# A change to a kernel

A Trainium2 kernel in Tile. Each change is traced through the code before it is run; then its result is given, and at the end why.

## The inputs

From the reference program:

~~~python
D_MODEL = 1024
BATCH = 1
SEQ = 256
DEPTH = 1
POOL_GROUPS = 4
POOL_WINDOWS = (2, 4, 8, 16)
POOL_GROUP_W = 128
POOL_W = POOL_GROUPS * POOL_GROUP_W
POOL_OUT_GROUP_W = D_MODEL // POOL_GROUPS
ATTN_HEADS = 16
HEAD_DIM = 64
ATTN_W = ATTN_HEADS * HEAD_DIM
Q_BLOCK = 128
N_BRANCH = 2
IN_W = POOL_W + 3 * ATTN_W + ATTN_HEADS + N_BRANCH * D_MODEL
PEER_HEADS = 8
N_KEYS = 128
N_EXPERTS = N_KEYS * N_KEYS
PEER_HALF = 128
PEER_KEY_DIM = 2 * PEER_HALF
PEER_TOPK = 16
TOK_CHUNK = 128
N_MOD = 6
EPS = 1e-6
NEG_INF = -1e30
DEPTH_2 = 2
N_A_LAYERS = DEPTH_2 // 2
N_B_LAYERS = DEPTH_2 - N_A_LAYERS
D_FF = 2816
RWKV_HEAD = 64
RWKV_HEADS = D_MODEL // RWKV_HEAD
LORA_DECAY = 64
LORA_AAA = 64
LORA_GATE = 160
RWKV_LN_EPS = 64e-5
N_SHIFT_MIX = 6
DIFF_HEAD = 64
DIFF_HEADS = D_MODEL // (2 * DIFF_HEAD)
DIFF_V_HEAD = 2 * DIFF_HEAD
NORM_EPS = 1e-6
SUBLN_EPS = 1e-5
_drawn_inputs = setup_inputs
def setup_inputs(seed=0):
    out = dict(first_inputs(seed))
    for name, value in second_inputs(seed + 1).items():
        if name != "x":
            out[name + "_2"] = value
    return out
def setup_inputs(seed=0):
    import zlib
    import numpy as np
    out = dict(_drawn_inputs(seed))
    spreads = {}
    factors = {'norm1_g': 3.675,
     'pool_scale': 4.824,
     'norm2_g': 8.656,
     'ffn_norm_2': 3.25,
     'mix_norm_2': 4.357,
     'rwkv_w1_2': 7.176,
     'rwkv_w2_2': 6.918,
     'rwkv_a0_2': 4.648,
     'rwkv_k_k_2': 64.0,
     'rwkv_k_a_2': 8.0,
     'rwkv_ln_g_2': 64.0,
     'rwkv_ln_b_2': 64.0,
     'kv_norm_2': 44.414,
     'k_norm_2': 52.389,
     'diff_q_norm_2': 64.0,
     'diff_subln_2': 64.0,
     'diff_lambda_2': 3.587}
    for name, (base, spread) in spreads.items():
        noise = np.random.default_rng([zlib.crc32(name.encode()), seed]).standard_normal(out[name].shape)
        drawn = base * np.exp(spread * noise) if base else spread * noise
        out[name] = __import__('jax').numpy.asarray(drawn.astype(out[name].dtype))
    for name, factor in factors.items():
        out[name] = (out[name] * factor).astype(out[name].dtype)
    return out
~~~

## The kernel

This version passes the check below. Parts that the changes do not touch are left out, as marked.

~~~python
import itertools
from contextlib import ExitStack
import numpy as np
import concourse.bass as bass
import concourse.tile as tile
from concourse import mybir
F32 = mybir.dt.float32
F32R = mybir.dt.float32r
BF16 = mybir.dt.bfloat16
F16 = mybir.dt.float16
U32 = mybir.dt.uint32
AF = mybir.ActivationFunctionType
ALU = mybir.AluOpType
AX = mybir.AxisListType
PSUM = bass.MemoryType.PSUM
T = 256
EO="l0 k1 k0 l1 r0 w0|K0 K1 R1 R0 P0 P1 P2 P3"
OS="iissiissisiissiisisisss"
RB={"i0": "C", "i1": "DE", "l0": "C", "l1": "DE", "c0": "C", "c1": "DE", "o": "AAB", "t": "AAB", "fv": "AAB", "fc": "C", "fg": "AAB", "f0": "C", "f1": "DE", "bo": "AAB", "p": "DE", "kq": "DE", "w": "C"}
OA="viiviviilitlitttiiicviLTcLcccTTccTccc"
OB="cocooocccfccfccOffcOOOFFppppFFqqrr"
KS=5
ASD=(0,2,4)
# ... lines 24 to 29 stand in the diff
NF = 2816
KF = NF // 128
def chained(*gens):
    for g in gens:
        yield from g
def weave(*gens):
    live = list(gens)
    while live:
        live = [g for g in live if next(g, live) is not live]
class Builder:
    def __init__(self, tc, ctx, a):
        self.tc, self.nc, self.ctx, self.a = tc, tc.nc, ctx, a
        self.uid = 0
        self.turn, self.banks = {}, BANKS
        self.const = ctx.enter_context(tc.tile_pool(name="const", bufs=1))
        self.slabs = ctx.enter_context(tc.tile_pool(name="slabs", bufs=1))
        self.ps = ctx.enter_context(tc.tile_pool(name="ps", bufs=1, space=PSUM))
        self.small = ctx.enter_context(tc.tile_pool(name="small", bufs=1))
        self.xs = ctx.enter_context(tc.tile_pool(name="xs", bufs=1))
        self.xpool = ctx.enter_context(tc.tile_pool(name="xres", bufs=1))
    def nm(self, s):
        self.uid += 1
        return f"{s}_{self.uid}"
    def bank(self, kind="g"):
        n = self.turn[kind] = self.turn.get(kind, -1) + 1
        tag = self.banks[kind][n % len(self.banks[kind])]
        return self.ps.tile([128, 512], F32, tag=tag, bufs=BANK_BUFS[tag], name=self.nm("bk" + tag))
# ... lines 57 to 61 left out
    def setup(self):
# ... lines 63 to 65 left out
        self.ident = self.load_const("ident")
        self.blk = self.load_const("blk")
        mask = self.load_const("mask")
        self.identb = self.const.tile([128, 128], BF16, name="identb")
        self.maskb = self.const.tile([128, 128], BF16, name="maskb")
        nc.vector.tensor_copy(self.identb, self.ident)
        nc.vector.tensor_copy(self.maskb, mask)
    def v(self, name, c):
        return self.vec[:, VEC[name], c:c + 1]
    def slab(self, src, n=1024, lo_eng=None):
# ... lines 76 to 80 left out
        nc.scalar.activation(hi[:, :n], raw[:, :n], AF.Copy)
        (lo_eng or nc.vector).tensor_tensor(lo[:, :n], raw[:, :n], hi[:, :n], op=ALU.subtract)
        return hi, lo
    def forget_slab(self):
# ... lines 85 to 91 left out
        nc.scalar.activation(v(hi), r, AF.Copy)
        nc.gpsimd.tensor_tensor(v(lo), r, v(hi), op=ALU.subtract)
        return hi, lo
    def mm3(self, out, slab, k0, kn, m, xh, xl, first, last, fresh=False):
        nc = self.nc
        hi, lo = slab
        h = hi[:, :kn * m].rearrange("p (k m) -> p k m", k=kn)
        l = lo[:, :kn * m].rearrange("p (k m) -> p k m", k=kn)
        order = [(w, x, i) for i in range(kn) for w, x in ((h, xh), (h, xl))] + [(l, xh, i) for i in range(kn)]
        if fresh:
            order = [(w, x, i) for w, x in ((h, xh), (l, xh), (h, xl)) for i in range(kn)]
        for n, (w, x, i) in enumerate(order):
            nc.tensor.matmul(out, w[:, i], x[k0 + i], start=first and n == 0, stop=last and n == 3 * kn - 1)
    def split(self, hi, lo, src):
        self.nc.scalar.activation(hi, src, AF.Copy)
        self.nc.vector.tensor_tensor(lo, src, hi, op=ALU.subtract)
    def lnexp(self, after):
        with self.tc.issue_after(after.ins):
# ... lines 110 to 115 left out
    def rsqrt(self, v, s):
# ... lines 117 to 119 left out
        for _ in range(2):
# ... lines 121 to 132 left out
    def progressive(self, pool, x, after):
        nc, ps, sq = self.nc, self.bank("s"), []
        self.lnexp(after)
        def squares(j):
            sq.append(pool.tile([128, 2, T], F32, tag="sqp", bufs=2, name=self.nm("sq")))
# ... lines 138 to 144 left out
    def sumsq_acc(self, pool, x, gname=None):
        nc, n = self.nc, 2 if gname else 1
        acc = []
        for c in range(NC):
# ... lines 149 to 154 left out
            else:
                acc.append(t)
# ... lines 157 to 164 left out
    def xsplit(self, x, gname, pool=None):
        nc = self.nc
        hs, ls = self.xtiles(pool)
        for c, (h, l) in enumerate(zip(hs, ls)):
            g = self.v(gname, c) if isinstance(gname, str) else gname[:, c:c + 1]
            nc.scalar.activation(h, x[:, c], AF.Copy, scale=g)
            nc.vector.scalar_tensor_tensor(l, x[:, c], g, h, op0=ALU.mult, op1=ALU.subtract)
        return hs, ls
    def ffn(self, x, i, final=None, shared=None, sums=False):
        nc, tc = self.nc, self.tc
        with tc.tile_pool(name=f"ffn{i}", bufs=1) as pool:
# ... lines 176 to 196 left out
            for j in range(KF // 2):
                banks = []
                for gu in range(2):
# ... lines 200 to 203 left out
                    banks.append(bk[:, :].rearrange("p (e t) -> p e t", e=2))
# ... lines 205 to 209 left out
                nc.vector.tensor_tensor(g, banks[0], rb, op=ALU.mult)
                last = nc.scalar.activation(g, g, AF.Silu)
                nc.vector.tensor_tensor(u, banks[1], rb, op=ALU.mult)
# ... lines 213 to 222 left out
            for mp in range(NC // 2):
                bk = self.bank("g")
                for e in range(2):
                    m = 2 * mp + e
                    o = bk[:, e * T:(e + 1) * T]
                    for k0 in range(0, KF, 8):
                        kn = min(8, KF - k0)
                        s = self.slab(w_out[m, :, k0:k0 + kn].rearrange("p k m -> p (k m)"), kn * 128)
                        self.mm3(o, s, k0, kn, 128, hh, hl, k0 == 0, k0 + kn == KF)
# ... lines 232 to 243 left out
    def mod_block(self, e, aside=False):
# ... lines 245 to 247 left out
        if aside:
            nc.gpsimd.tensor_tensor(raw, raw, self.cb, op=ALU.mult)
            nc.scalar.activation(raw, raw, AF.Copy, accum_out=self.mod[:, e:e + 1])
# ... lines 251 to 259 left out
    def modulated(self, pool, x, rstd, wsc, wsh):
        nc = self.nc
        hs, ls = self.xtiles()
        for c, (h, l) in enumerate(zip(hs, ls)):
# ... lines 264 to 271 left out
        bk = self.bank("g")
        for e in range(2):
            self.mm3(bk[:, e * T:(e + 1) * T], self.slab(src[b + e], lo_eng=lo_eng), 0, NC, 128, xh, xl, True, True)
        return bk[:, :].rearrange("p (e t) -> p e t", e=2)
    def tm_block(self, src, b, xh, xl):
        nc = self.nc
        bk = self.bank("g")
        for half in range(2):
            hi, lo = self.slab(src[b, half])
            h = hi[:, :].rearrange("p (k m) -> p k m", k=4)
            l = lo[:, :].rearrange("p (k m) -> p k m", k=4)
            for tt in range(2):
                o = bk[:, tt * 256:(tt + 1) * 256]
                for i in range(4):
                    k = half * 4 + i
                    xht, xlt = xh[k][:, tt * 128:(tt + 1) * 128], xl[k][:, tt * 128:(tt + 1) * 128]
                    nc.tensor.matmul(o, xht, h[:, i], start=k == 0 and tt == 0, stop=False)
                    nc.tensor.matmul(o, xlt, h[:, i], start=False, stop=False)
                    nc.tensor.matmul(o, xht, l[:, i], start=False, stop=k == 7 and tt == 1)
        return bk[:, :].rearrange("p (e t) -> p e t", e=2)
    def softmax_rows(self, pool, bk, n, w, rec_tag):
        nc = self.nc
        mx = pool.tile([128, 4], F32, tag="mx", bufs=4, name=self.nm("mx"))
        sm = pool.tile([128, 4], F32, tag="sm", bufs=4, name=self.nm("sm"))
        P = pool.tile([128, 2 * w], F32, tag="P" + rec_tag, bufs=2, name=self.nm("P"))
        Pv = P[:, :].rearrange("p (n w) -> p n w", n=n)
        nc.vector.tensor_reduce(mx[:, :n], bk, axis=AX.X, op=ALU.max)
        nc.vector.tensor_scalar(mx[:, :n], mx[:, :n], -1.0, None, op0=ALU.mult)
        for i in range(n):
# ... lines 301 to 306 stand in the diff
        self.gain = self.small.tile([128, NC], F32, name="gain")
        with tc.tile_pool(name="front", bufs=1) as pool:
            self.cb = pool.tile([128, D], F32, name="cb")
            nc.scalar.dma_start(self.cb[:1], a["c"])
            self.ones2 = self.const.tile([128, T], F32, name="ones")
            self.ones = self.ones2[:, :128]
            nc.vector.memset(self.ones2, 1.0)
            for i in range(2):
                bk = self.bank("s")
                nc.tensor.matmul(bk, self.ones[:1], self.cb[:1, 512 * i:512 * i + 512], start=True, stop=True)
                nc.scalar.activation(self.cb[:, 512 * i:512 * i + 512], bk, AF.Copy)
            self.vec = self.load_const("vecs")
            x = self.new_x()
            for c in range(NC):
                nc.scalar.dma_start(x[:, c], a["xT"][:, c])
            self.setup()
            wpool = pool.tile([128, 4, 256], F32, name="wpool")
            icnt = pool.tile([128, 4, T], F32, name="icnt")
            fcon = pool.tile([128, 7 + 16], F32, name="fcon")
            rstd = self.rstd_from(pool, self.sumsq(pool, x), D, 1e-6)
            for c in range(NC):
# ... lines 328 to 345 left out
            def mod(n):
                for _ in range(n):
# ... lines 348 to 360 left out
            nc.vector.tensor_scalar(fz, f, fcon[:, 6:7], None, op0=ALU.add)
            nc.scalar.activation(fa, fz, AF.Abs)
            nc.scalar.activation(fa, fa, AF.Exp, scale=-1.0)
            fl = nc.scalar.activation(fa, fa, AF.Ln, bias=self.one_col)
            nc.vector.scalar_tensor_tensor(fa, fz, 0.0, fa, op0=ALU.min, op1=ALU.subtract)
            nc.vector.tensor_tensor_scan(F, self.ones2, fa, 0.0, op0=ALU.mult, op1=ALU.add)
            Fh = pool.tile([128, T], F32R, name="Fh")
            Fl = pool.tile([128, T], F32R, name="Fl")
            self.split(Fh, Fl, F)
            FA = pool.tile([128, T], F32R, name="FA")
            FB0 = pool.tile([128, T], F32, name="FB0")
            nc.vector.tensor_scalar(fz, Fh, fcon[:, 0:1], fcon[:, 2:3], op0=ALU.mult, op1=ALU.add)
            nc.vector.scalar_tensor_tensor(FA, Fl, fcon[:, 1:2], fz, op0=ALU.mult, op1=ALU.add)
            nc.vector.tensor_scalar(fa, Fh, fcon[:, 3:4], fcon[:, 5:6], op0=ALU.mult, op1=ALU.add)
            nc.vector.scalar_tensor_tensor(FB0, Fl, fcon[:, 4:5], fa, op0=ALU.mult, op1=ALU.add)
            with tc.issue_after(fl.ins):
                nc.scalar.dma_start(wpool, a["w_pool"])
                nc.scalar.dma_start(icnt, a["icnt"])
            for j in range(4):
                bk = pair(28, j)
                with tc.issue_after(fl.ins):
# ... lines 382 to 387 stand in the diff
                v = pool.tile([128, 2, 256], F32, tag="v", bufs=2, name=self.nm("v"))
                nc.scalar.activation(kk, pair(12, m), AF.Copy)
                mod(1)
                nc.scalar.activation(q, pair(4, m), AF.Copy, scale=0.125)
                mod(1)
                nc.scalar.activation(v, self.tm_block(a["w_v"], m, xh, xl), AF.Copy)
                mod(2)
                return kk, q, v
            def attend(m, kk, q, v):
                FB = pool.tile([128, 4, T], F32R, tag="FB", bufs=2, name=self.nm("FB"))
# ... lines 398 to 439 stand in the diff
                y[2 * m], y[2 * m + 1] = t[:, 0], t[:, 1]
            kqv = project(0)
            for m in range(4):
                attend(m, *kqv)
                if m < 3:
                    kqv = project(m + 1)
            u = pool.tile([128, 4, T + 16], F32, name="u")
            u2 = pool.tile([128, 4, T + 16], F32, name="u2")
            pooled = pool.tile([128, 4, T], F32, name="pooled")
            nc.gpsimd.memset(u[:, :, :16], 0.0)
            nc.gpsimd.memset(u2[:, :, :16], 0.0)
            for j in range(2):
                bk = pair(0, j)
                nc.scalar.activation(u[:, 2 * j:2 * j + 2, 16:], bk, AF.Copy)
                nc.scalar.activation(pooled[:, 2 * j:2 * j + 2], bk, AF.Copy)
            src, dst = u, u2
            for s in range(4):
                d = 1 << s
                nc.vector.tensor_tensor(dst[:, s:, 16:], src[:, s:, 16:], src[:, s:, 16 - d:16 - d + T], op=ALU.add)
                t = pool.tile([128, T], F32, tag="pw", bufs=2, name=self.nm("pw"))
# ... lines 460 to 465 stand in the diff
                bk = self.bank("s")
                for e in range(2):
                    c = 2 * g + e
                    nc.tensor.matmul(bk[:, e * T:(e + 1) * T], wpool[:, g, e * 128:(e + 1) * 128], pooled[:, g],
                                     start=True, stop=True)
                    t = pool.tile([128, T], F32, tag="yt", bufs=3, name=self.nm("yt"))
                    nc.vector.scalar_tensor_tensor(t, bk[:, e * T:(e + 1) * T], self.v("pool_scale", c), sga[:, c],
                                                   op0=ALU.mult, op1=ALU.mult)
                    nc.vector.tensor_tensor(t, t, y[c], op=ALU.add)
                    h = pool.tile([128, T], F32R, tag=f"yh{c}", name=self.nm("yh"))
                    l = pool.tile([128, T], F32R, tag=f"yl{c}", name=self.nm("yl"))
                    self.split(h, l, t)
                    yh.append(h)
                    yl.append(l)
            mod(6 * NC)
            nc.vector.tensor_tensor(self.gain, self.vec[:, VEC["final_g"]], self.vec[:, VEC["ffn_norm0"]], op=ALU.mult)
            squares, total = self.progressive(pool, x, last)
            for j in range(4):
                if j:
                    bk = self.fm_pair(a["w_out"], 2 * j, yh, yl)
                else:
                    bk = self.bank("g")
                    slabs = [self.slab(a["w_out"][e]) for e in range(2)]
                    for k0, kn in ((0, KS), (KS, NC - KS)):
                        for e in range(2):
                            self.mm3(bk[:, e * T:(e + 1) * T], [t[:, k0 * 128:] for t in slabs[e]], k0, kn, 128, yh, yl,
# ... lines 492 to 502 left out
    def mm3_steps(self, out, slab, xh, xl, n=6):
# ... lines 504 to 506 left out
        for j, (w, x, i) in enumerate(order):
# ... lines 508 to 510 left out
    def peer(self, x, ss):
        nc, tc, a = self.nc, self.tc, self.a
        NI = 128
        HALF, QT = 64, 32
        TB = 16
        EXP_AT, SEL_AT = 13, 20
        self.banks, self.turn = PEER_BANKS, {}
        with tc.tile_pool(name="peer", bufs=1) as pool:
# ... lines 519 to 524 left out
            A = [None] * 4
            def quarter(q, p=pool, bufs=2):
                A[q] = p.tile([128, QT, T], F32, tag="A", bufs=bufs, name=self.nm("A"))
            def expert(n):
                o = 2 * n % QT
                return A[2 * n // QT][:, o:o + 2]
# ... lines 531 to 537 left out
            def u_run(lo, hi, lo_eng=None):
                for _ in chained(*(u_pair(n, lo_eng) for n in range(lo, hi))):
# ... lines 540 to 542 left out
            with tc.tile_pool(name="topk", bufs=1) as tp:
# ... lines 544 to 546 left out
                with tc.issue_after(self.modulate_end):
# ... lines 548 to 554 left out
                for j in range(8):
                    q = tp.tile([128, 2, T], F32, tag="q", bufs=2, name=self.nm("q"))
                    bk = self.fm_pair(a["w_query"], 2 * j, hh, hl, nc.gpsimd)
                    nc.scalar.activation(q, bk, AF.Copy)
# ... lines 559 to 564 left out
                    nc.scalar.activation(sc[:, :, 2 * j:2 * j + 2],
                                         b2[:, :].rearrange("p (t e n) -> p t e n", t=2, e=2), AF.Copy)
# ... lines 567 to 573 left out
                with tc.issue_after(self.modulate_end):
# ... lines 575 to 604 left out
                for r, p in ((0, af), (1, bf)):
                    o = tp.tile([128, 16, 16], F32, name=f"sel{r}")
                    for tt in range(2):
                        th = slice(8 * tt, 8 * tt + 8)
# ... lines 609 to 615 left out
                    sel.append(o)
                u_run(0, EXP_AT, nc.gpsimd)
                with tc.issue_after(u_pair.act.ins):
# ... lines 619 to 624 left out
                for src, dst, sc_ in ((sel[0], i1T, 1.0), (sel[1], i2T, 1.0), (ge, gT, 32768.0)):
                    bk = self.bank("s")
                    with tc.issue_after(u_pair.mm.ins):
                        for tt in range(2):
                            nc.tensor.transpose(bk[:, tt * 128:(tt + 1) * 128],
                                                src[:, 8 * tt:8 * tt + 8].rearrange("p h j -> p (h j)"), self.ident)
# ... lines 631 to 635 left out
            with tc.tile_pool(name="gate", bufs=1) as gpool:
                def gate(r):
                    for tb in range(T // TB):
                        ts = slice(tb * TB, (tb + 1) * TB)
                        hs = slice(tb * TB // 2, (tb + 1) * TB // 2)
# ... lines 641 to 651 left out
                        for h in range(0, TB, 8):
# ... lines 653 to 660 left out
                            for q in range(2):
                                w = A[2 * r + q][:, :, tb * TB + h:tb * TB + h + 8]
                                g = bk[:, :].rearrange("p (t i) -> p i t", t=8)[:, QT * q:QT * q + QT]
                                nc.vector.scalar_tensor_tensor(w, g, 1.0 / 32768.0, w, op0=ALU.mult, op1=ALU.mult)
                def v_pair(n):
# ... lines 666 to 682 left out
                    else:
                        for e in range(2):
                            for p, t in enumerate(terms(e)):
# ... lines 686 to 692 left out
                acc = [self.bank("s") for _ in range(4)]
                for _ in chained(*(v_pair(n) for n in range(q))):
# ... lines 695 to 698 left out
                for _ in chained(*(v_pair(n) for n in range(2 * q, 4 * q))):
# ... lines 700 to 705 left out
        self.banks, self.turn = BANKS, {}
# ... lines 707 to 726 left out
    def rwkv(self, x, ss):
        nc, tc, a = self.nc, self.tc, self.a
        self.banks = {**BANKS, **RB}
        LC = float(np.exp(-0.5))
        with tc.tile_pool(name="rwkv", bufs=1) as pool:
# ... lines 732 to 754 left out
            def mix(i, slots, first=False):
                hh, ll = (fmv(b8(s, F32R)) for s in slots)
                hs, ls = [], []
                for c in range(NC):
# ... lines 759 to 765 left out
                    if first:
                        nc.vector.scalar_tensor_tensor(H[:, c], x[:, c], self.v("mix_norm0", c), rstd,
                                                       op0=ALU.mult, op1=ALU.mult)
                        nc.scalar.activation(t, H[:, c], AF.Copy, scale=nmu[:, c:c + 1])
# ... lines 770 to 772 left out
                    nc.scalar.activation(hh[:, c], t, AF.Copy)
                    nc.gpsimd.tensor_tensor(ll[:, c], t, hh[:, c], op=ALU.subtract)
                    hs.append(hh[:, c])
                    ls.append(ll[:, c])
# ... lines 777 to 790 left out
            for g in range(4):
                cs = slice(2 * g, 2 * g + 2)
# ... lines 793 to 797 left out
            def kpair(j):
                bk = self.fm_pair(a["rk_k"], 2 * j, *xk)
                nc.scalar.activation(k[:, 2 * j:2 * j + 2], bk, AF.Copy)
# ... lines 801 to 803 left out
            def la():
                st["ta"] = lora1(a["rk_a1"], 64, mix(4, (9, 10)), AF.Copy, "ta")
            def w2a2():
                tw, ta = st["tw"], st["ta"]
                w2, a2 = wide(a["rk_w2"], 64), wide(a["rk_a2"], 64)
                for c in range(NC):
                    bk = self.bank("w")
                    cs = slice(c * 128, (c + 1) * 128)
# ... lines 812 to 815 left out
                pre = self.lnexp(last).ins
                st["pre"] = pre
# ... lines 818 to 823 left out
            pre, xr = st["pre"], st["xr"]
# ... lines 825 to 828 left out
            def keys(g):
                cs = slice(2 * g, 2 * g + 2)
                L, kk, sq, rv, rs = (t2(n) for n in ("acegi", "bdfhj", "fghij")[min(g, 2)])
                P, kr, ic = sw[:, cs], k[:, cs], sa[:, cs]
# ... lines 833 to 837 left out
                with tc.issue_after(pre):
                    for e in range(2):
                        nc.scalar.activation(kk[:, e], kr[:, e], AF.Copy, scale=self.v("rk_kk", 2 * g + e))
                    for e in range(2):
                        nc.vector.tensor_tensor_scan(L[:, e], rmask, P[:, e], 0.0, op0=ALU.mult, op1=ALU.add)
                        nc.gpsimd.tensor_scalar(t_[:, e], chunks(ic[:, e]), -1.0, self.v("rk_ka", 2 * g + e),
                                                op0=ALU.add, op1=ALU.mult)
                    self.rsq_block(kk, 0.0, 1.0, sq, rv, rs, mx=1e-24, kind="kq")
                    nc.vector.tensor_tensor(a_, ch(L[:, :]), ch(P), op=ALU.subtract)
                    nc.scalar.activation(P, L, AF.Exp, scale=-LC)
                    nc.scalar.activation(L, L, AF.Exp, scale=LC)
                    nc.scalar.activation(a_, a_, AF.Exp, scale=-LC)
                nc.gpsimd.tensor_copy(PC[:, cs], ch(P)[:, :, :, 63])
                nc.vector.tensor_tensor(kk, kk, rs, op=ALU.mult)
                nc.vector.scalar_tensor_tensor(a_, ch(kk[:, :]), -1.0, a_, op0=ALU.mult, op1=ALU.mult)
                nc.gpsimd.tensor_tensor(kk, kk, ic, op=ALU.mult)
                nc.vector.scalar_tensor_tensor(ch(kr), t_, 1.0, ch(kr), op0=ALU.add, op1=ALU.mult)
                for e in range(2):
                    for par in range(2):
                        ci = chunks(L[:, e])[:, par::2]
                        nc.vector.tensor_tensor(bk[:, e, par::2, 1 - par], chunks(kk[:, e])[:, par::2], ci, op=ALU.mult)
                        nc.gpsimd.tensor_tensor(bk[:, e, par::2, par], chunks(kr[:, e])[:, par::2], ci, op=ALU.mult)
            brow = [slice(32 * b, 32 * b + 32) for b in range(4)]
            flat = lambda t: t[:, :, :].rearrange("p h t -> p (h t)")
            def products(c):
                for e in range(2):
                    pr = slice(64 * e, 64 * e + 64)
                    bk = self.bank("p")
                    b5 = bk[:, :].rearrange("p (k a t) -> p k a t", k=4, a=2)
                    for ch in range(4):
                        nc.tensor.matmul(b5[:, ch].rearrange("p a t -> p (a t)"),
                                         BK[c][pr, ch].rearrange("p a t -> p (a t)"),
                                         AR[c][pr, ch].rearrange("p a t -> p (a t)"), start=True, stop=True)
# ... lines 871 to 873 left out
            def inverse(n):
# ... lines 875 to 894 left out
                for l in range(1, 5):
# ... lines 896 to 898 left out
                    nc.scalar.activation(T1, b1, AF.Copy)
# ... lines 900 to 905 left out
                for b in (0, 2):
# ... lines 907 to 911 left out
                    nc.scalar.activation(T2[brow[b + 1]], b1[brow[b + 1]], AF.Copy)
                yield
                for b in (0, 2):
# ... lines 915 to 919 left out
                    hs = slice(h0, h0 + 8)
                    nc.scalar.activation(X[brow[b], :, hs, 32:64], v4(b2[brow[b]]), AF.Copy)
# ... lines 922 to 924 left out
            def queries(j, xs):
# ... lines 926 to 936 left out
                nc.scalar.activation(bon[:, 2 * j:2 * j + 2], bb[:, :].rearrange("p (e t) -> p e t", e=2), AF.Copy)
            UVp, UV = [], []
            def values(j, xs):
                bk = self.tm_block(a["rk_v"], j, *xs)
                for par in range(2):
                    pr = slice(64 * par, 64 * par + 64)
                    nc.scalar.activation(UVp[par][pr, :, 4 * j:4 * j + 4],
                                         bk[pr].rearrange("p e (h i) -> p e h i", h=4), AF.Copy)
                yield
            PM = [None, None]
            def pm_tiles(A):
                PM[A] = [b8(s)[:, :].rearrange("p (k h t) -> p k h t", k=4, h=8) for s in ((13, 14), (5, 6))[A]]
            late = {}
            def gate_lora():
# ... lines 951 to 956 left out
                late["pre"] = self.lnexp(nc.scalar.activation(late["tgb"], bk[:32, :T], AF.Sigmoid)).ins
# ... lines 958 to 977 left out
            acts.update({"K": keys, "R": lambda j: queries(j, xr), "P": products})
# ... lines 979 to 982 left out
            for o in "is":
                for _ in env[o]:
                    pass
            def lookups(A):
                for cp in range(2):
                    bk = self.bank(("l0", "l1")[A])[:, :].rearrange("p (i q t) -> p i q t", q=2, i=4)
                    for par in range(2):
                        ch = 2 * cp + par
                        kr, br = slice(64 * par, 64 * par + 64), slice(64 * (1 - par), 128 - 64 * par)
                        for i in range(4):
                            for q in range(2):
                                h = 8 * A + 2 * i + q
                                nc.tensor.matmul(bk[br, i, q], PM[A][0][kr, ch, 2 * i + q], UV[ch][kr, h], start=True,
                                                 stop=True, tile_position=(64 * par, 64 * (1 - par)))
                        nc.scalar.activation(UV[ch][br, 8 * A:8 * A + 8], bk[br].rearrange("p i q t -> p (i q) t"),
                                             AF.Copy)
                    yield
            BT = [None, None]
            def transposed(A):
                BT[A] = b8((2, 12)[A])[:, :].rearrange("p (k c n) -> p k c n", k=4, c=4)
                for c in range(4 * A, 4 * A + 4):
                    t = t2(("ab", "hi")[A][c % 2], (4, 128))
# ... lines 1005 to 1007 left out
                    for ch in range(4):
                        nc.tensor.transpose(bk[:, ch * 128:(ch + 1) * 128], t[:, ch], self.ident)
                    nc.scalar.activation(BT[A][:, :, c % 4], bk[:, :].rearrange("p (k n) -> p k n", k=4), AF.Copy)
                    yield
            states = [[], []]
            def chain(A):
                S, kind = None, ("c0", "c1")[A]
                hp0 = 4 * A
                hold = [t[:, 4 * i:4 * i + 4] for t in (t2(n, (8, 64)) for n in ("cd", "fg")[A]) for i in range(2)]
                for ch in range(4):
                    par, cp = ch % 2, ch // 2
                    br = slice(64 * (1 - par), 128 - 64 * par)
                    u = UV[ch][br, 8 * A:8 * A + 8].rearrange("p (i q) t -> p i q t", q=2)
                    states[A].append(S)
                    if S is not None:
                        for q in range(2):
                            er = slice(64 * q, 64 * q + 64)
                            bk = self.bank(kind)[:, :T].rearrange("p (i t) -> p i t", i=4)
                            for i in range(4):
                                nc.tensor.matmul(bk[br, i], AR[hp0 + i][er, ch, 0], S[er, i], start=True, stop=True,
# ... lines 1028 to 1035 left out
                    nc.scalar.activation(u, bk[br], AF.Copy)
                    yield
                    if ch < 3:
                        bs = self.bank(kind)[:, :T].rearrange("p (i t) -> p i t", i=4)
                        for i in range(4):
                            for e in range(2):
                                nc.tensor.matmul(bs[64 * e:64 * e + 64, i], BT[A][:, ch, i, 64 * e:64 * e + 64],
                                                 UV[ch][:, 2 * (hp0 + i) + e], start=True, stop=True)
                        Sn, Sd = hold[ch], hold[3]
                        if S is None:
                            nc.vector.tensor_copy(Sn, bs)
                        else:
                            nc.gpsimd.tensor_tensor(Sd, S, PC[:, hp0:hp0 + 4, ch:ch + 1].to_broadcast([128, 4, 64]),
                                                    op=ALU.mult)
                            nc.vector.tensor_tensor(Sn, bs, Sd, op=ALU.add)
                        S = Sn
                        yield
            def outputs(A):
                hp0 = 4 * A
                for ch in range(4):
                    par, cp, S = ch % 2, ch // 2, states[A][ch]
                    by = self.bank("o")[:, :T].rearrange("p (i t) -> p i t", i=4)
                    ie = [(i, e, slice(64 * e, 64 * e + 64)) for i in range(4) for e in range(2)]
                    for i, e, er in ie:
                        nc.tensor.matmul(by[er, i], UV[ch][:, 2 * (hp0 + i) + e], PM[A][1][:, ch, 2 * i + e],
                                         start=i == 0, stop=S is None and i == 3)
                    for i, e, er in ie if S is not None else ():
                        nc.tensor.matmul(by[er, i], S[er, i], AR[hp0 + i][er, ch, 1], start=False, stop=i == 3)
                    nc.scalar.activation(Y[:, hp0:hp0 + 4, 64 * ch:64 * ch + 64], by, AF.Copy)
# ... lines 1065 to 1067 left out
            run = lambda g: [None for _ in g]
# ... lines 1069 to 1076 left out
            def finish(j):
                A = j // 2
                if j % 2 == 0:
                    tails[:] = [t[:, 1024 * k:1024 * k + 1024].rearrange("p (c t) -> p c t", c=4)
                                for t in [b8(i) for i in ((2, 13, 11), (5, 12, 14))[A]] for k in range(2)]
                    if A == 0:
# ... lines 1083 to 1085 left out
                        for i, t in enumerate(late["g2b"]):
                            nc.sync.dma_start(t, a["rk_g2"][128:, 512 * i:512 * i + 512])
                g2, g2b, tg, tgb = late["g2"], late["g2b"][A], late["tg"], late["tgb"]
                vb, yc, sq, v, s = (t[:, 2 * (j % 2):2 * (j % 2) + 2] for t in tails[:5])
                for par in range(2):
                    pr = slice(64 * par, 64 * par + 64)
                    bv = self.bank("fv")[:, :T].rearrange("p (e k t) -> p e k t", e=2, k=2)
                    for e in range(2):
                        for t in range(2):
                            h = 4 * j + 2 * e
                            nc.tensor.transpose(bv[:, e, t], UVp[par][pr, t, h:h + 2].rearrange("p h i -> p (h i)"),
                                                self.ident[pr, pr])
                    nc.scalar.activation(vb.rearrange("p e (k t) -> p e k t", k=4)[:, :, par::2], bv, AF.Copy)
                cs = slice(2 * j, 2 * j + 2)
# ... lines 1100 to 1106 left out
                for e in range(2):
                    fs = slice((2 * j + e) * 128, (2 * j + e + 1) * 128)
# ... lines 1109 to 1111 left out
                rs = self.rsq_block(bk, 64e-5, 64.0, sq, v, s, kind=("f0", "f1")[A])
# ... lines 1113 to 1117 left out
                for e in range(2):
                    c = 2 * j + e
                    self.split(yhh[:, c], yll[:, c], yc[:, e])
                    yh.append(yhh[:, c])
                    yl.append(yll[:, c])
                yield
            part = lambda i: self.out_part(x, a["rk_o"], i, yh, yl)
            p0 = part(0)
            env = {"c": chain(1), "o": outputs(0), "f": chained(finish(0), finish(1)), "p": p0, "O": outputs(1),
# ... lines 1127 to 1131 left out
        self.banks = BANKS
        return x
    def out_part(self, x, w, part, yh, yl, lo_eng=None):
        nc = self.nc
        k0, kn = ((0, 4), (4, 2), (6, 2))[part]
        n = 128 * kn
        m = 0
        for i in ((0, 1, 2, 3), (4, 5), (6, 7))[part]:
            hi, lo = self.slab(w[i], lo_eng=lo_eng)
            for o in range(0, 1024, 2 * n):
                bk = self.bank("g")
                for e in range(2):
                    es = slice(o + n * e, o + n * e + n)
                    self.mm3(bk[:, e * T:(e + 1) * T], (hi[:, es], lo[:, es]), k0, kn, 128, yh, yl, True, True)
# ... lines 1146 to 1155 left out
    def diff(self, x, kvh, kvl, kvr):
        nc, tc, a = self.nc, self.tc, self.a
        lam_init = 0.8 - 0.6 * float(np.exp(-0.3))
        with tc.tile_pool(name="diff", bufs=1) as pool:
            qn, kn = (pool.tile([128, NC, T], F32, name=n) for n in ("qn", "kn"))
# ... lines 1161 to 1167 left out
            for tt in range(2):
                nc.tensor.transpose(bk[:, tt * 128:(tt + 1) * 128], kvr[:, tt * 128:(tt + 1) * 128], self.ident)
            nc.vector.tensor_copy(rcol, bk[:, 0:T:128])
            def keys(m):
                self.norm_heads(pool, kn[:, 2 * m:2 * m + 2], self.fm_pair(a["w_k"], 2 * m, kvh, kvl), kvr,
                                self.v("heads_g", 0))
            def values(m):
                bk = self.tm_block(a["w_vs"], m, kvh, kvl)
                for tt in range(2):
                    nc.scalar.activation(v[:, tt, 256 * m:256 * m + 256], bk[:, tt], AF.Copy, scale=rcol[:, tt:tt + 1])
            def queries(m):
                self.norm_heads(pool, qn[:, 2 * m:2 * m + 2], self.fm_pair(a["w_q"], 2 * m, xh, xl), rstd, cols[:, 0:1])
            xh, xl = self.xsplit(x, "mix_norm1")
            keys(0)
            values(0)
            rstd = self.rstd_from(pool, self.sumsq_acc(pool, x)[:, 0], D, 1e-6)
            cols = pool.tile([128, 2], F32, name="cols")
            nc.vector.tensor_scalar(cols[:, 0:1], self.v("heads_g", 1), 0.125, None, op0=ALU.mult)
            nc.vector.tensor_scalar(cols[:, 1:2], self.v("heads_g", 2), 1.0 - lam_init, None, op0=ALU.mult)
            ls = pool.tile([128, 2], F32, name="ls")
            nl = pool.tile([128, 1], F32, name="nl")
            nc.vector.tensor_tensor(lam[:, 0:4:2], lam[:, 0:4:2], lam[:, 1:4:2], op=ALU.mult)
            nc.vector.tensor_reduce(ls, lam[:, 0:4:2], axis=AX.X, op=ALU.add)
            nc.scalar.activation(ls, ls, AF.Exp)
            nc.vector.tensor_tensor(nl, ls[:, 1:2], ls[:, 0:1], op=ALU.subtract)
            nc.vector.tensor_scalar(nl, nl, -lam_init, None, op0=ALU.add)
            abb = pool.tile([128, 384], BF16, name="abb")
            nc.vector.tensor_copy(abb, ab)
            ids = pool.tile([128, 8, 128], BF16, name="ids")
            for h in range(8):
# ... lines 1198 to 1216 stand in the diff
                for c in range(2):
                    h = 2 * m + c
                    tb = self.bank("n")
                    for i, P in ((0, P0), (1, P1)):
                        p, q = P[0][0][:, c], P[1][0][:, c]
                        nc.vector.tensor_scalar(p, p, P[0][1][:, c:c + 1], None, op0=ALU.mult)
                        nc.vector.scalar_tensor_tensor(p, q, P[1][1][:, c:c + 1], p, op0=ALU.mult, op1=ALU.add)
                        for s in range(i + 1):
                            o = 128 * i if s == 0 else 256
                            nc.tensor.transpose(tb[:, o:o + 128], p[:, 128 * s:128 * s + 128], self.ident)
                    pt = pool.tile([128, 384], F32, tag="pt", bufs=3, name=self.nm("pt"))
                    if c % 2:
                        nc.vector.tensor_copy(pt, tb[:, :384])
                    else:
                        nc.scalar.activation(pt, tb[:, :384], AF.Copy)
                    o = yb[:, c * T:(c + 1) * T]
                    vs = slice(128 * h, 128 * h + 128)
                    nc.tensor.matmul(o, v[:, 0, vs], pt[:, :256], start=True, stop=False)
                    nc.tensor.matmul(o[:, 128:], v[:, 1, vs], pt[:, 256:], start=False, stop=True)
                o = yb[:, :].rearrange("p (c t) -> p c t", c=2)
                sq, w, rs = (pool.tile([128, 2, T], F32, tag="nh" + n, bufs=2, name=self.nm("on")) for n in "qvs")
                nc.scalar.activation(sq, o, AF.Square)
                bk = self.bank("n")[:, :].rearrange("p (c t) -> p c t", c=2)
                for c in range(2):
                    nc.tensor.matmul(bk[:, c], self.ones, sq[:, c], start=True, stop=True)
                nc.vector.tensor_scalar(w, bk, -0.5 / 128, -0.5e-5, op0=ALU.mult, op1=ALU.add)
                self.rsqrt(w, rs)
                nc.vector.scalar_tensor_tensor(rs, o, cols[:, 1:2], rs, op0=ALU.mult, op1=ALU.mult)
                h = pool.tile([128, 2, T], F32R, tag=f"yh{m}", name=self.nm("yh"))
                l = pool.tile([128, 2, T], F32R, tag=f"yl{m}", name=self.nm("yl"))
                self.split(h, l, rs)
# ... lines 1248 to 1253 stand in the diff
            for m in range(4):
                attend(m)
                if m < 3:
                    values(m + 1)
# ... lines 1258 to 1263 stand in the diff
        return x
def trainium_blocks(tc, a, out):
    with ExitStack() as ctx:
        b = Builder(tc, ctx, a)
        x, ss = b.front()
        b.peer(x, ss)
        b.rwkv(x, b.ffn(x, 0, final="final_g", sums=True))
        b.ffn(x, 1)
        with tc.tile_pool(name="shared", bufs=1) as shared:
            kv = b.ffn(x, 2, shared=shared)
            b.diff(x, *kv)
        b.ffn(x, 3)
        for c in range(NC):
            tc.nc.sync.dma_start(out[:, c], x[:, c])
VECN = (["norm1_g", "norm2_g", "final_g", "pool_scale", "mix_norm0", "mix_norm1", "kv_norm"]
        + [f"mu{i}" for i in range(6)] + ["rk_w0", "rk_a0", "rk_kk", "rk_ka", "rk_rk", "rk_lng", "rk_lnb"]
        + ["heads_g"] + [f"ffn_norm{i}" for i in range(4)] + [f"b_mod{i}" for i in range(6)])
VEC = {n: i for i, n in enumerate(VECN)}
def fm(w):
    k, m = w.shape
    return w.reshape(k // 128, 128, m // 128, 128).transpose(2, 1, 0, 3)
# ... lines 1285 to 1295 left out
def constants():
    g = {}
    g["ident"] = np.eye(128, dtype=np.float32)
# ... lines 1299 to 1307 left out
    for m in (1, 2, 4, 8, 16):
        same = b[:, None] // (2 * m) == b[None] // (2 * m)
        lm.append(same & (b[:, None] % (2 * m) < m) & (b[None] % (2 * m) >= m))
    lm.append(b[:, None] == b[None])
# ... lines 1312 to 1326 left out
def layout(inp):
# ... lines 1328 to 1354 left out
    for n, s in (("w0", "w0"), ("a0", "a0"), ("kk", "k_k"), ("ka", "k_a"), ("lng", "ln_g"), ("lnb", "ln_b")):
        vecs["rk_" + n] = f(f"rwkv_{s}_2")[0]
    vecs["rk_rk"] = f("rwkv_r_k_2")[0].reshape(D)
    for i, n in enumerate("rk"):
# ... lines 1359 to 1390 left out
~~~

## The check

Each version is built for the chip and then run in the instruction-level simulator with its race detector on. The run must end, and the outputs must be finite and agree with the reference within bounds. A version can fail by a data race, a semaphore race, a deadlock, NaN or inf, wrong values, a read of memory that it has not written, or a refusal by the build. The simulator fills memory that was never written with NaN and refuses most reads of bytes that still belong to an earlier tile. Tile gives a tile its slot at its first write; tiles of one tag take their slots in the order in which the code first writes them, while other ready work may be reordered; a deadlock over slots is found when the kernel is built. The race detector takes semaphore waits and drains, with what follows from them, as order. Queue order serves between TensorE's matmuls and transposes, except in the row-tile case below; on another engine it does not order a compute instruction's write after an earlier compute instruction's read, whatever the distance. It also counts as data races, when nothing orders them, two engines on one PSUM bank and 32-partition quadrant, reads included; two matmuls from different row tiles of one tiling mode into one bank and quadrant; and two Pool instructions in which different Q7 cores both read or both write the same 16 partitions, the cores being counted from each operand's start partition. A wait on an engine's compute instruction covers its earlier compute instructions. Most reads of SBUF or PSUM bytes last written under another tensor's name are refused, padding included.

## Change 1, to the kernel above

~~~diff
--- before.py
+++ after.py
@@ -24,6 +24,7 @@
 RAW = 5
 BANK_BUFS = {"A": 2, "B": 1, "C": 3, "D": 1, "E": 1}
 BANKS = {"g": "AAB", "s": "C", "n": "DE"}
+ATT_BANKS = {"g": "A", "s": "CCCB", "n": "DE"}
 PEER_BANKS = {"g": "A", "t": "BE", "s": "CCCD"}
 D = 1024
 NC = D // 128
@@ -301,6 +302,11 @@
             nc.scalar.activation(Pv[:, i], bk[:, i], AF.Exp, bias=mx[:, i:i + 1], accum_out=sm[:, i:i + 1])
         nc.vector.reciprocal(sm[:, :n], sm[:, :n])
         return Pv, sm
+    def scores(self):
+        S0 = [self.bank("s")[:, :T].rearrange("p (c w) -> p c w", c=2) for _ in range(2)]
+        S1 = [self.bank("s")[:, :].rearrange("p (c w) -> p c w", c=2) for _ in range(2)]
+        regions = [(e, c, i, (S0, S1)[i][e][:, c], c == 0) for c in range(2) for i in range(2) for e in range(2)]
+        return S0, S1, regions
     def front(self):
         nc, tc, a = self.nc, self.tc, self.a
         self.mod = self.small.tile([128, 6 * NC], F32, name="mod")
@@ -382,6 +388,7 @@
                     last = nc.scalar.activation(sgb[:, 2 * j:2 * j + 2], bk, AF.Sigmoid)
             pre = self.lnexp(last).ins
             y = [None] * NC
+            self.banks = ATT_BANKS
             def project(m):
                 kk = pool.tile([128, 2, T], F32, tag="k", bufs=2, name=self.nm("k"))
                 q = pool.tile([128, 2, T], F32, tag="q", bufs=2, name=self.nm("q"))
@@ -398,42 +405,44 @@
                 for j in range(4):
                     h = 4 * m + j
                     nc.vector.tensor_scalar(FB[:, j], FB0, fcon[:, 7 + h:8 + h], None, op0=ALU.mult)
-                P0, P1 = [], []
-                for e in range(2):
-                    p0 = 64 * e
-                    S0 = self.bank("s")[:, :T].rearrange("p (n w) -> p n w", n=2)
-                    S1 = self.bank("s")[:, :].rearrange("p (n w) -> p n w", n=2)
-                    for c in range(2):
-                        for i, o in ((0, S0[:, c]), (1, S1[:, c])):
-                            w = 128 * (i + 1)
-                            qs = slice(128 * i, 128 * i + 128)
-                            pr = slice(p0, p0 + 64)
-                            nc.tensor.matmul(o, q[pr, c, qs], kk[pr, c, :w], start=True, stop=False)
-                            nc.tensor.matmul(o, FA[pr, qs], FB[pr, 2 * c + e, :w], start=False, stop=False)
-                            nc.tensor.matmul(o[:, 128 * i:w], self.identb, self.maskb, start=False, stop=True)
-                    with tc.issue_after(pre):
-                        P0.append(self.softmax_rows(pool, S0, 2, 128, "a"))
-                        P1.append(self.softmax_rows(pool, S1, 2, 256, "b"))
+                S0, S1, regions = self.scores()
+                rows = [slice(64 * e, 64 * e + 64) for e in range(2)]
+                for e, c, i, o, first in regions:
+                    nc.tensor.matmul(o, q[rows[e], c, 128 * i:128 * i + 128], kk[rows[e], c, :128 * i + 128],
+                                     start=first, stop=False)
+                for e, c, i, o, first in regions:
+                    nc.tensor.matmul(o, FA[rows[e], 128 * i:128 * i + 128], FB[rows[e], 2 * c + e, :128 * i + 128],
+                                     start=False, stop=False)
+                for e, c, i, o, first in regions:
+                    nc.tensor.matmul(o[:, 128 * i:], self.identb, self.maskb, start=False, stop=not first)
+                with tc.issue_after(pre):
+                    P0 = [self.softmax_rows(pool, S, 2, 128, "a") for S in S0]
+                    P1 = [self.softmax_rows(pool, S, 2, 256, "b") for S in S1]
                 yb = self.bank("s")
-                for j in range(4):
-                    e, p0, c = j % 2, 64 * (j % 2), j // 2
-                    pa = P0[e][0][:, c]
-                    pb = P1[e][0][:, c]
-                    nc.vector.tensor_scalar(pa, pa, P0[e][1][:, c:c + 1], None, op0=ALU.mult)
-                    nc.vector.tensor_scalar(pb, pb, P1[e][1][:, c:c + 1], None, op0=ALU.mult)
-                    tb = self.bank("n")
-                    nc.tensor.transpose(tb[:, :128], pa, self.ident)
-                    nc.tensor.transpose(tb[:, 128:256], pb[:, :128], self.ident)
-                    nc.tensor.transpose(tb[:, 256:384], pb[:, 128:], self.ident)
-                    pt = pool.tile([128, 384], F32, tag="pt", bufs=3, name=self.nm("pt"))
-                    if j % 2:
-                        nc.vector.tensor_copy(pt, tb[:, :384])
-                    else:
-                        nc.scalar.activation(pt, tb[:, :384], AF.Copy)
-                    o = yb[p0:p0 + 64, c * T:(c + 1) * T]
-                    vh = slice(64 * j, 64 * j + 64)
-                    nc.tensor.matmul(o, v[:, 0, vh], pt[:, :256], start=True, stop=False)
-                    nc.tensor.matmul(o[:, 128:], v[:, 1, vh], pt[:, 256:], start=False, stop=True)
+                for c in range(2):
+                    pts = []
+                    for e in range(2):
+                        (Pa, sma), (Pb, smb) = P0[e], P1[e]
+                        pa, pb = Pa[:, c], Pb[:, c]
+                        nc.vector.tensor_scalar(pa, pa, sma[:, c:c + 1], None, op0=ALU.mult)
+                        nc.vector.tensor_scalar(pb, pb, smb[:, c:c + 1], None, op0=ALU.mult)
+                        tb = self.bank("n")
+                        nc.tensor.transpose(tb[:, :128], pa, self.ident)
+                        nc.tensor.transpose(tb[:, 128:256], pb[:, :128], self.ident)
+                        nc.tensor.transpose(tb[:, 256:384], pb[:, 128:], self.ident)
+                        pt = pool.tile([128, 384], F32, tag="pt", bufs=3, name=self.nm("pt"))
+                        if e:
+                            nc.vector.tensor_copy(pt, tb[:, :384])
+                        else:
+                            nc.scalar.activation(pt, tb[:, :384], AF.Copy)
+                        pts.append(pt)
+                    for e, pt in enumerate(pts):
+                        vh = slice(64 * (2 * c + e), 64 * (2 * c + e) + 64)
+                        nc.tensor.matmul(yb[rows[e], c * T:(c + 1) * T], v[:, 0, vh], pt[:, :256], start=True, stop=False)
+                    for e, pt in enumerate(pts):
+                        vh = slice(64 * (2 * c + e), 64 * (2 * c + e) + 64)
+                        nc.tensor.matmul(yb[rows[e], c * T + 128:(c + 1) * T], v[:, 1, vh], pt[:, 256:],
+                                         start=False, stop=True)
                 t = pool.tile([128, 2, T], F32, tag=f"yb{m}", name=self.nm("yb"))
                 nc.vector.tensor_tensor(t, yb[:, :].rearrange("p (e t) -> p e t", e=2), sgb[:, 2 * m:2 * m + 2],
                                         op=ALU.mult)
@@ -460,6 +469,7 @@
                 nc.gpsimd.tensor_tensor(t, dst[:, s, 16:], icnt[:, s], op=ALU.mult)
                 nc.gpsimd.tensor_tensor(pooled[:, s], t, pooled[:, s], op=ALU.subtract)
                 src, dst = dst, src
+            self.banks = BANKS
             yh, yl = [], []
             for g in range(4):
                 last = nc.scalar.activation(sga[:, 2 * g:2 * g + 2], pair(20, g), AF.Sigmoid)
@@ -1198,19 +1208,15 @@
                 nc.gpsimd.tensor_scalar(ids[:, h], self.ident, 2.0 ** -(h + 1), None, op0=ALU.mult)
             yh, yl = [], []
             def attend(m):
-                P0, P1 = [], []
-                for e in range(2):
-                    pr = slice(64 * e, 64 * e + 64)
-                    S0 = self.bank("s")[:, :T].rearrange("p (n w) -> p n w", n=2)
-                    S1 = self.bank("s")[:, :].rearrange("p (n w) -> p n w", n=2)
-                    for c in range(2):
-                        h = 2 * m + c
-                        for i, o in ((0, S0[:, c]), (1, S1[:, c])):
-                            w = 128 * (i + 1)
-                            nc.tensor.matmul(o, qn[pr, h, 128 * i:128 * i + 128], kn[pr, h, :w], start=True, stop=False)
-                            nc.tensor.matmul(o, ids[:, h], abb[:, 128 * i:128 * i + w], start=False, stop=True)
-                    P0.append(self.softmax_rows(pool, S0, 2, 128, f"a{e}"))
-                    P1.append(self.softmax_rows(pool, S1, 2, 256, f"b{e}"))
+                S0, S1, regions = self.scores()
+                for e, c, i, o, first in regions:
+                    pr, h = slice(64 * e, 64 * e + 64), 2 * m + c
+                    nc.tensor.matmul(o, qn[pr, h, 128 * i:128 * i + 128], kn[pr, h, :128 * i + 128],
+                                     start=first, stop=False)
+                for e, c, i, o, first in regions:
+                    nc.tensor.matmul(o, ids[:, 2 * m + c], abb[:, 128 * i:256 * i + 128], start=False, stop=not first)
+                P0 = [self.softmax_rows(pool, S, 2, 128, f"a{e}") for e, S in enumerate(S0)]
+                P1 = [self.softmax_rows(pool, S, 2, 256, f"b{e}") for e, S in enumerate(S1)]
                 yb = self.bank("s")
                 for P in (P0, P1):
                     nc.vector.tensor_scalar(P[1][1][:, :2], P[1][1][:, :2], nl, None, op0=ALU.mult)
@@ -1248,6 +1254,7 @@
                 for c in range(2):
                     yh.append(h[:, c])
                     yl.append(l[:, c])
+            self.banks = ATT_BANKS
             keys(1)
             queries(0)
             queries(1)
@@ -1258,6 +1265,7 @@
                 if m < 2:
                     keys(m + 2)
                     queries(m + 2)
+            self.banks = BANKS
             for i in range(3):
                 for _ in self.out_part(x, a["w_do"], i, yh, yl, nc.gpsimd if i == 2 else None):
                     pass
~~~

### Trace

**Step 1. The hunks.**
- Hunk 1 adds `ATT_BANKS`: "g" on tag A (2 slots), "s" cycling C, C, C, B, "n" on D, E.
- Hunk 2 adds `scores()`: four "s" banks and eight regions, with `first = c == 0`.
- Hunk 3 sets `ATT_BANKS` in `front` before `project`.
- Hunk 4 rewrites `front.attend`: score matmuls in three passes, one `start` per bank, four softmaxes, and reordered `yb` matmuls with tags `pt`, D, E.
- Hunk 5 restores `BANKS` before the pool-branch loop.
- Hunk 6 rewrites the score part of `diff.attend` in two passes.
- Hunks 7 and 8 set and restore the banks in `diff`.

**Step 2. The "s" rotation.** `self.turn` is not reset, so the counter n starts at an offset that lines left out decide. Each `attend` in `front` takes five "s" banks: four in `scores()`, then `yb`. Any four consecutive n give three C and one B. `BANK_BUFS` has C 3 and B 1, so the four score tiles fit together.

With offset 0:
- m=0 has S0[0], S0[1], S1[0] on C, S1[1] on B (n=3), and `yb` on C (n=4).
- m=1 has n=5..8, which is C, C, B, C, with `yb` on C (n=9).
- m=3 has n=15..18, which is B, C, C, C, with `yb` on B (n=19).

No tag is new, so PSUM stays at 2+1+3+1+1 = 8 banks.

**Step 3. Can the scores wait on a slot for ever?** The slot could be held by the previous `yb`. Its last reader in `front` is `nc.vector.tensor_tensor(t, yb..., sgb...)`, which comes earlier in the code and needs nothing from the new scores. In `diff` the readers are the `Square` and `scalar_tensor_tensor(rs, o, ...)`, also earlier.

The first-write order on the score tiles is S0[0], S0[1], S1[0], S1[1]. Each needs only tiles of earlier code released. The new `yb` has the tag of S0[0] (n+4) and needs a score tile released. Those are last read by `tensor_reduce` and the `Exp` in `softmax_rows`, and neither depends on `yb`. The chain has no cycle.

**Step 4. Softmax tags.**
- `mx` and `sm` have `bufs=4`, and four calls are live per `attend`, which is exactly four slots.
- In `front`, tags "Pa" and "Pb" have `bufs=2` with two calls each.
- The next trip's tiles wait for the `tensor_scalar` and transposes of this trip, which come earlier in the code.
- Within a trip the `sm` tiles are released only after the scaling, and no fifth `sm` is asked for before that.
- In `diff` the tags Pa0, Pa1, Pb0, Pb1 hold one tile each per trip.

All counts fit.

**Step 5. One start per bank.** The Trainium skill, "PSUM — Partial Sum Buffer", states that a first matmul clears the written bits of the whole bank on the quadrants it writes. It also states that a matmul without the flag overwrites where the bit is clear. It names this idiom as valid for groups on disjoint columns.

For bank S1[0], all outputs span 128 partitions:
1. c=0 q·k with start clears the bank and writes columns 0..255.
2. c=1 q·k without start writes columns 256..511 where the bits are clear, so it overwrites.
3. The FA·FB pass adds on both ranges.
4. The mask pass adds at `o[:, 128:]`, columns 128..255 and 384..511.

For S0[e] the ranges are 0..127 and 128..255, with the mask at `o[:, 0:]`. c is the outer loop of `regions`, so the start comes first in each bank. `stop=not first` is true at c=1 of the last pass, which is the last matmul into that bank. The sums equal the old ones.

**Step 6. Row tiles.** Do matmuls from different row tiles meet in one bank? e=0 uses partitions 0..63 and writes S0[0] and S1[0]. e=1 uses partitions 64..127 and writes S0[1] and S1[1]. These are four distinct tiles live at once, and so four distinct banks.

The mask matmul contracts over 128 rows, a different tiling mode from the 64-row ones. The check counts only row tiles of one tiling mode, so queue order serves there.

Across trips a bank may pass from an e=0 tile to an e=1 tile. The new tile's first write waits for the release, which follows the softmax reads, which in turn waited on the matmuls. That is semaphore order.

**Step 7. Shapes and indices.**
- For i=1: `q[rows[e], c, 128:256]` is [64,128], `kk[..., :256]` is [64,256], and o is [128,256].
- For i=0 the width is 128.
- `FB[rows[e], 2*c+e]` is unchanged.
- In `diff`, `abb[:, 128*i:256*i+128]` gives 0:128 and 128:384, the same as the old `128*i + w`.
- `h = 2*m + c` is unchanged.
- `P0[e]` and `P1[e]` still map to bank e.

The operands, dtypes and engines are those of the removed lines.

**Step 8. The `yb` groups in `front`.** The old j equals 2c+e, so `vh` is the same. For c=0 the sequence is:
1. Start on partitions 0..63, columns 0..255.
2. Start on partitions 64..127.
3. The two accumulations on columns 128..255.

Does the second start clear the first group's bits? It clears only quadrants 2 and 3, while the first group sits in quadrants 0 and 1. For c=1 the starts clear the bits after c=0 has finished, and the data in columns 0..255 stays. All four matmuls contract over 128 rows, so they are one row tile.

`pt` has three slots with two live per c. The fourth `pt` waits on the c=0 matmuls, which precede it in the code. `tb` alternates D and E, and each is read by one engine.

**Step 9. "g" on A only.**
- In `project` each pair or `tm_block` bank is copied out at once.
- In the pooling part, `pair(0, j)` is read by two ScalarE copies.
- In `diff`, `keys` and `queries` hold one "g" bank through `norm_heads`, whose body is left out. One call receives one bank, so two slots suffice on the printed lines.
- `mod(n)` and the line that sets `yb` use in `diff` up to the c loop are partly left out.

An extra "s" bank taken in an unseen helper would shift the offset, but four consecutive n still give three C and one B. `keys(0)` and `values(0)` run under `BANKS`, and a B tile taken there is copied out before the scores need it.

**Step 10. Removed waits.** The old form held only three "s" slots, and the slot waits serialized e=1 behind e=0's softmax. Those waits ordered only bank reuse, and the new tiles do not share banks within a trip. The `issue_after(pre)` block still encloses all four softmaxes. In each bank the VectorE reduce precedes the `Exp` through `mx`, so the two readers are ordered by data. After the restores, `BANKS["g"]` is indexed modulo 3, which is valid for any counter.

**Step 11. Forecast.** No step reached a fault. The riskiest new access is the c=1 q·k matmul without start into a reused bank. It is closed by `c == 0` in `regions` together with `for c in range(2)` as the outer loop, which clears the bank's bits on all four quadrants first. Next in risk is the zero slack in PSUM slots, which "CCCB" closes. The remaining risk is a check on grouped start and stop flags, which no printed line shows. The version is expected to pass.

Verdict before the run: it passes the check (chance of passing: 85 in 100).

### Result

The version passed the check. It also gave the right result on a Trainium2 chip.

## Why change 1 passed

A near version failed with a data race:

~~~text
PsumBankConflict: PSUM bank conflict (core 0): PE WRITE(bkC_104_769) and the earlier PE WRITE(bkC_104_769) both use PSUM bank 0, partitions 0-31, and nothing orders them: the earlier instruction is PE instruction #373 and engine PE is only synchronized with PE instructions through #322. PSUM collision: two Tensor Engine matmuls from different row tiles (stationary operands at SBUF partitions 0 and 64, tiling mode 64x128) write the same PSUM bank quadrant (partitions 0-127 and 0-127) without ordering. The PE array runs different row tiles of one tiling mode concurrently; on trn2 this is NRT error 1004 (PSUM_COLLISION) at 4 or more fp32 columns per matmul and silently wrong sums at 1-2 columns [cut]
~~~

From that version to this one (the hunks that bear on the fault; 7 others are left out):

~~~diff
--- before.py
+++ after.py
@@ -25,4 +25,5 @@
 BANK_BUFS = {"A": 2, "B": 1, "C": 3, "D": 1, "E": 1}
 BANKS = {"g": "AAB", "s": "C", "n": "DE"}
+ATT_BANKS = {"g": "A", "s": "CCCB", "n": "DE"}
 PEER_BANKS = {"g": "A", "t": "BE", "s": "CCCD"}
 D = 1024
@@ -303,11 +304,8 @@
         return Pv, sm
     def scores(self):
-        S0 = self.bank("s")[:, :].rearrange("p (e c w) -> p e c w", e=2, c=2)
+        S0 = [self.bank("s")[:, :T].rearrange("p (c w) -> p c w", c=2) for _ in range(2)]
         S1 = [self.bank("s")[:, :].rearrange("p (c w) -> p c w", c=2) for _ in range(2)]
-        regions = []
-        for e in range(2):
-            for c in range(2):
-                regions += [(e, c, 0, S0[:, e, c], e == c == 0), (1 - e, c, 1, S1[1 - e][:, c], c == 0)]
-        return S0.rearrange("p e c w -> p (e c) w"), S1, regions
+        regions = [(e, c, i, (S0, S1)[i][e][:, c], c == 0) for c in range(2) for i in range(2) for e in range(2)]
+        return S0, S1, regions
     def front(self):
         nc, tc, a = self.nc, self.tc, self.a
@@ -391,4 +389,5 @@
             pre = self.lnexp(last).ins
             y = [None] * NC
+            self.banks = ATT_BANKS
             def project(m):
                 kk = pool.tile([128, 2, T], F32, tag="k", bufs=2, name=self.nm("k"))
~~~

The place most easily broken is the interleaving of 64-row matmuls. `regions` alternates e=0 (operands at partition 0) with e=1 (operands at partition 64), and both write all 128 output partitions.

The deciding rule is in the message and in the Trainium skill, "PSUM — Partial Sum Buffer": matmuls from different row tiles of one tiling mode must not write one bank and quadrant unsynchronised. Queue order does not cover them.

The line that keeps it right is `S0 = [self.bank("s")[:, :T]... for _ in range(2)]`, with `(S0, S1)[i][e][:, c]`, so each e has its own tile. Four score tiles are then live, and `"s": "CCCB"` gives three C and one B for any four consecutive turns, matching `BANK_BUFS`.

The near version took one bank, `"p (e c w) -> p e c w"`, and wrote `S0[:, e, c]` from both row tiles. The message names `bkC_104_769` twice, stationary operands at partitions 0 and 64, mode 64x128. The pair is likely two q·k matmuls into `S0` in `front`. Disjoint columns do not separate them. That version on a chip: not run.

The skipped `start` at c=1 is safe because `c == 0` comes first in each bank and clears its bits. This version was also right on the chip.

The trace in hindsight. The forecast was right. Step 6 decided it, one bank per row tile, with step 2's count of three C and one B. Step 11 ranked the missing `start` as riskiest, but the near run failed on step 6's risk.

Step 9 is false in "the line that sets `yb` use in `diff` up to the c loop are partly left out": those lines are printed in the change. Step 10 overstates "serialized e=1 behind e=0's softmax": with three C slots, e=1's `S0` could take the third, and its `S1` waited.

Steps 2 and 9 rested on left-out lines (counter offset, `norm_heads`, `mod`). The pass settles those doubts and the one about a check on start and stop flags.

To carry over. When matmuls of one tiling mode whose operands start at partitions 0 and 64 write the same quadrants and are regrouped or packed to save PSUM, check that each row tile writes its own bank tile, or that a wait or an explicit drain orders them, since disjoint columns and queue order do not separate them. Then count the live tiles against the slots of each tag in the rotation.
